# A change to a kernel

A Trainium2 kernel in raw Bass. Each change is traced through the code before it is run; then its result is given, and at the end why.

## The inputs

From the reference program:

~~~python
D_MODEL = 1024
BATCH = 1
SEQ = 256
DEPTH = 1
HEAD_DIM = 64
A_HEADS = 8
B_HEADS = 8
IDX_HEADS = 8
IDX_DIM = 64
DILATED_PATTERNS = ((128, 1), (512, 4), (2048, 16))
TOPK_MAX = 256
D_A = A_HEADS * HEAD_DIM
D_B = B_HEADS * HEAD_DIM
D_FF = ((8 * D_MODEL + 767) // 768) * 256
ROPE_THETA = 10000.0
RMS_EPS = 1e-6
BLOCK = 128
ATTN_SCALE = HEAD_DIM ** -0.5
IDX_SCALE = (IDX_DIM ** -0.5) * (IDX_HEADS ** -0.5)
IN_SPLITS = (D_A, D_A, D_A, D_B, HEAD_DIM, HEAD_DIM, IDX_HEADS * IDX_DIM, IDX_DIM, IDX_HEADS, D_MODEL, D_MODEL)
IN_OFFSETS = tuple(int(o) for o in np.cumsum(IN_SPLITS)[:-1])
D_IN = int(sum(IN_SPLITS))
MIX_WIDTH = D_MODEL
N_HEADS = (MIX_WIDTH // 2) // HEAD_DIM
N_KV_HEADS = 2
ATTN_WIDTH = N_HEADS * HEAD_DIM
KV_WIDTH = N_KV_HEADS * HEAD_DIM
CONV_CH = MIX_WIDTH - ATTN_WIDTH
CONV_GROUPS = CONV_CH // HEAD_DIM
CONV_W = 31
IN_WIDTH = ATTN_WIDTH + 2 * KV_WIDTH + 2 * CONV_CH
Q_BLOCK = 128
GRID_W = 64
ROPE_AXIS_DIM = HEAD_DIM // 2
def setup_inputs(seed=0):
    out = dict(first_inputs(seed))
    for name, value in second_inputs(seed + 1).items():
        if name != "x":
            out[name + "_2"] = value
    return out
def setup_inputs(seed=0):
    import zlib
    import numpy as np
    out = dict(_drawn_inputs(seed))
    spreads = {}
    factors = {'norm1_g_2': 3.384,
     'q_norm_g_2': 8.0,
     'k_norm_g_2': 8.0,
     'conv_b_2': 15.24,
     'conv_ln_g_2': 13.416,
     'conv_ln_b_2': 24.819,
     'norm2_g_2': 10.3,
     'final_g_2': 8.218}
    for name, (base, spread) in spreads.items():
        noise = np.random.default_rng([zlib.crc32(name.encode()), seed]).standard_normal(out[name].shape)
        drawn = base * np.exp(spread * noise) if base else spread * noise
        out[name] = __import__('jax').numpy.asarray(drawn.astype(out[name].dtype))
    for name, factor in factors.items():
        out[name] = (out[name] * factor).astype(out[name].dtype)
    return out
~~~

## The kernel

This version passes the check below. Parts that the changes do not touch are left out, as marked.

~~~python
from contextlib import ExitStack
import numpy as np
import concourse.bass as bass
from concourse import mybir
F32 = mybir.dt.float32
F32R = mybir.dt.float32r
U32 = mybir.dt.uint32
ALU = mybir.AluOpType
ACT = mybir.ActivationFunctionType
AX_X = mybir.AxisListType.X
P = 128
T = 256
TT = T // P
D = 1024
KD = D // P
HD = 64
NH = 8
FF = 2816
KF = FF // P
TOPK = 64
TAPS = 31
PAD = (TAPS - 1) // 2
POOL_TAPS = 17
PE_TAPS = 28
# ... lines 25 to 31 stand in the diff
NGATE = 2 * KD
CC = 4
EPS = 1e-6
NNORM = 6
TURNED = (0, 1, 3, 4)
SCALE = HD ** -0.5
IDX_SCALE = (HD ** -0.5) * (NH ** -0.5)
MASKED = -1e30
TAKEN = -3e38
GRAIN = 2048
POOL_CUTS = 4
RING = 3
GRANULES = (["qi0", "qi1", "small", "qb0", "qb1", "qa0", "qa1", "ka0", "ka1", "va0", "va1"]
# ... lines 45 to 52 left out
def slot_source(n):
# ... lines 54 to 57 left out
    i, first = int(i), n - int(i)
    if WIDE[kind]:
        return first + 2 * (i % 2), i // 2
    return first + 2 * (i // 2), i % 2
# ... lines 62 to 74 left out
C_ID, C_COS, C_SIN, C_ACOS, C_ASIN = 0, 128, 256, 384, 512
C_MEAN, C_IOTA, C_LOGC, C_CAUSAL = 640, 768, 784, 784 + 512
NCONST = 784 + 1024
G_NORM, G_QK, G_TAP, G_CONV, G_KEYS = 0, 32, 160, 160 + CC * TAPS, 160 + CC * TAPS + 3 * CC
NPARAM = G_KEYS + 2 * NKEY
def constants():
    c = np.zeros((P, NCONST), np.float32)
    c[:, C_ID:C_ID + P] = np.eye(P)
    half = HD // 2
# ... lines 84 to 86 left out
    for t in range(TT):
# ... lines 88 to 98 left out
        count = ((dist >= 0) & (dist <= P)).astype(np.int64)
        for dilation in (4, 16):
            count += (dist >= 0) & (dist % dilation == 0)
        c[:, C_LOGC + t * T:C_LOGC + (t + 1) * T] = np.where(count > 0, np.log(np.maximum(count, 1)), MASKED)
# ... lines 103 to 114 left out
    def plan(self, pool, name, bank=None):
# ... lines 116 to 121 left out
    def bank(self, name):
        return self.banks[self.at[name][0]]
# ... lines 124 to 138 left out
    def empty(self, ins, name, uses=1):
# ... lines 140 to 170 left out
        for half in range(2):
# ... lines 172 to 219 left out
    for half in range(2):
# ... lines 221 to 228 left out
        for half in range(2):
# ... lines 230 to 232 left out
        for half in range(2):
# ... lines 234 to 268 left out
        for half in range(2):
            ps.plan(None, ("mix", t, half), bank=(0, 1, 2, 5)[t * 2 + half])
def kernel_body(nc, x_in, stream, consts_in, params_in, norm_final, norm2_g, final_g,
                           peer_u, peer_v, out):
    with ExitStack() as ctx:
        def sb(name, shape, dt=F32):
            return ctx.enter_context(nc.sbuf_tensor(name, shape, dt))
        def sem(name):
            return ctx.enter_context(nc.semaphore(name))
# ... lines 278 to 324 left out
        u_rows = [at(f"u_row{i}", col, [P, D]) for i, col in enumerate(u_cols)]
        v_rows = [at(f"v_row{i}", col, [P, D]) for i, col in enumerate(v_cols)]
        assert RING == 3 and len(set(u_cols + v_cols)) == 4 * BATCHES
        assert r0 + 2048 + 128 + 256 <= x0
        X = at("residual", x0, [P, TT, D])
# ... lines 330 to 332 left out
        diag = at("diag", x0 + 2 * D, [P, ETOP, P])
# ... lines 334 to 337 left out
        hn = at("hn", x0 + 8 * D, [P, TT, D])
# ... lines 339 to 354 left out
        hot = full[:, 0, :].rearrange("p (w a b) -> p w a b", w=2, b=ETOP)
# ... lines 356 to 363 left out
        root = sb("root", [P, 2 * NNORM])
        rstd = sb("rstd", [P, 2 * NNORM])
# ... lines 366 to 378 left out
        s_top = sb("s_top", [P, 2, ETOP])
        s_idx = sb("s_idx", [P, 3, 2, ETOP], U32)
        c_top = sb("c_top", [P, 3, ETOP])
        c_best = at("c_best", c0 + 11 * ETOP, [P, ETOP])
        c_pos = sb("c_pos", [P, ETOP], U32)
        c_digit = sb("c_digit", [P, 2, ETOP], U32)
        c_part = sb("c_part", [P, 2, ETOP])
        expert = sb("expert", [P, 3, ETOP], U32)
        expert_v = at("expert_of_v", c0 + 8 * ETOP, [P, 3, ETOP], U32)
        c_scalars = sb("c_scalars", [P, 3, 3, 1])
        c_neg, c_sum, c_rs = (c_scalars[:, i] for i in range(3))
        c_exp = at("c_exp", c0, [P, 3, ETOP])
        dots = at("dots", c0 + 3 * ETOP, [P, 3, ETOP])
        gelu = at("gelu", c0 + 6 * ETOP, [P, ETOP])
        mixw = at("mixw", c0 + 7 * ETOP, [P, ETOP])
        ident = consts[:, C_ID:C_ID + P]
        mean_w = consts[:, C_MEAN:C_MEAN + P]
        iota = consts[:, C_IOTA:C_IOTA + 16]
        final_gain = consts[:, C_LOGC:C_LOGC + D]
# ... lines 398 to 408 left out
        ps = Psum(banks, filled, emptied)
# ... lines 410 to 419 left out
        final_done = sem("final_gain_in")
        merged_sum = sem("merged_sum")
        merged_high = sem("merged_high")
        root_done = sem("root_done")
# ... lines 424 to 442 left out
        dve_step = sem("dve_step")
# ... lines 444 to 459 left out
        best_expert = sem("best_expert")
        low_read = sem("low_part_of_wp0_read")
        first_experts = sem("first_half_of_experts")
        rstd_done = sem("token_rstd_done")
        u_free = sem("u_batches_free")
        v_free = sem("v_batches_free")
        u_in = [sem(f"u_in{m}") for m in range(BATCHES)]
        v_in = [sem(f"v_in{m}") for m in range(BATCHES)]
        experts_ready = sem("experts_ready")
        v_named = sem("experts_of_v_named")
# ... lines 470 to 478 stand in the diff
            return params[:, G_TAP + c * TAPS + tap:G_TAP + c * TAPS + tap + 1]
        def first_tap(eng, acc, c):
            return eng.tensor_scalar(acc, conv_in[:, c, 0:T], tap_weight(0, c),
                                     params[:, G_CONV + c:G_CONV + c + 1], ALU.mult, ALU.add)
        def next_tap(eng, out_ap, acc, tap, c):
            return eng.scalar_tensor_tensor(out_ap, conv_in[:, c, tap:tap + T], tap_weight(tap, c), acc, ALU.mult, ALU.add)
        def rows_of(rows, m):
            return rows[2 * m:2 * m + 2]
        def was_read(eng, n):
            name = GRANULES[n]
# ... lines 489 to 494 left out
        def _(sp):
            def load(n):
                r, source = n % RING, slot_source(n)
                if source is None:
                    sp.dma_start(raw[r][:, :], stream[n]).then_inc(weight_in[r], 16)
                    return
                first, half = source
                sp.dma_start(raw[r][:, :].rearrange("p (g n) -> p g n", g=2),
                             stream[first:first + 2, :, half * D:(half + 1) * D].rearrange("g p n -> p g n")).then_inc(weight_in[r], 16)
            sp.dma_start(X[:, 0, :], x_in[0:P, :]).then_inc(x_in_done[0], 16)
            sp.dma_start(consts[:, 0:P], consts_in[:, 0:P]).then_inc(ident_done, 16)
            sp.dma_start(X[:, 1, :], x_in[P:2 * P, :]).then_inc(x_in_done[1], 16)
            load(0)
            sp.dma_start(params[:, :], params_in).then_inc(consts_done, 16)
            load(1)
            sp.dma_start(consts[:, P:], consts_in[:, P:]).then_inc(tables_done, 16)
            load(2)
            def load_query(h):
                sp.dma_start(query_w[h][:, :], stream[NSPLIT + h]).then_inc(
                    weight_in[(NSPLIT + h) % RING] if h < RING else late_weight_in[h - RING], 16)
            for n in range(RING, NSPLIT):
                sp.wait_ge(split_done, n - RING + 1)
                load(n)
                if GRANULES[n] == "wp2":
                    ps.full(sp, ("conv", 3))
                    load_query(5)
            for h in range(RING):
                sp.wait_ge(split_done, NSPLIT + h - RING + 1)
                load_query(h)
            sp.wait_ge(conv_out, 2)
            for h in (6, 7):
                load_query(h)
            sp.wait_ge(low_read, 1)
# ... lines 528 to 538 stand in the diff
            mm = nc.tensor.matmul
            parts_read = [0]
            def mm3(out_ap, left, right, first, last, resumed=False):
                mm(out_ap, left[0], right[0], start=first, stop=False, skip_group_check=resumed)
                mm(out_ap, left[0], right[1], start=False, stop=False, skip_group_check=resumed)
                return mm(out_ap, left[1], right[0], start=False, stop=last, skip_group_check=resumed)
            def high_part(name):
                pe.wait_ge(high_done, GRANULES.index(name) + 1)
            def low_part(name):
                if name == LOW_ON_DVE:
# ... lines 549 to 565 left out
            everything = slice(None)
            def keep_warm(n, bank=y_bank):
                for _ in range(n):
                    mm(bank[:, 0:P], ident, ident, start=True, stop=True)
            def normed_turn(i):
                begin, between, end = BRIDGE[i]
                keep_warm(begin)
                for t, half in norm_pieces(i):
# ... lines 574 to 578 left out
                    for c in range(4):
                        k = 4 * half + c
                        ins = nc.tensor.transpose(bank[:, c * P:(c + 1) * P], xs[:, t, k * P:(k + 1) * P], ident)
# ... lines 582 to 591 left out
            def by_parts(name, ws, source, chunks, outs, shaped, first, last):
                def high_products(t):
                    if first:
                        ps.start(pe, outs[t])
                    out = shaped(outs[t])
                    for k, w in zip(chunks, ws[0]):
                        for x in source:
                            mm(out, x[:, k, t * P:(t + 1) * P], w, start=first and k == chunks[0] and x is source[0], stop=False)
                def low_products(t):
                    out = shaped(outs[t])
                    for k, w in zip(chunks, ws[1]):
                        ins = mm(out, source[0][:, k, t * P:(t + 1) * P], w, start=False, stop=last and k == chunks[-1])
# ... lines 604 to 609 left out
            def wide(name, source, outs, half, first, last):
# ... lines 611 to 613 left out
                return by_parts(name, ws, source, range(4 * half, 4 * half + 4), outs, shaped, first, last)
# ... lines 615 to 634 left out
            def channels(bank, c, w, col, source, chunks, first=0, beside=False):
                for k in chunks:
                    ins = mm3(bank[:, c * T:(c + 1) * T], cut(w, everything, k - first, slice(col, col + P)),
                              cut(source, everything, k), k == first and not beside, k == chunks[-1],
                              beside or chunks[0] > first)
# ... lines 640 to 647 left out
            def turn(source, name, n):
                bank = ps.start(pe, name)
                for c in range(n):
                    ins = nc.tensor.transpose(bank[:, c * P:(c + 1) * P], source(c), ident)
                ps.fill(ins, name)
            def turn_queries(name, b, count, tiles=range(TT)):
                for t in tiles:
                    pe.wait_ge(rotated_done, count + t)
# ... lines 656 to 836 left out
            def out_products(q, t, *parts):
                n, first, last = GRANULES.index(f"wp{q}"), q // 2 == 0, q // 2 == 1
                w_parts = [w[parts_slot(n)][:, :].rearrange("p (g k n) -> p k g n", g=2, k=4) for w in (w_hi, w_lo)]
                acc = ps.bank(("out2", t, q % 2))[:, :].rearrange("p (g n) -> p g n", g=2)
                for part in parts:
                    w = w_parts[part == "low weights"]
                    y = yT_lo if part == "low tokens" else yT_hi
                    for k in range(4):
                        ins = mm(acc, y[:, 4 * (q // 2) + k, t * P:(t + 1) * P], w[:, k], start=first and part == "high" and k == 0,
# ... lines 846 to 852 left out
            def turn_of_out(t, half):
# ... lines 854 to 856 left out
                for c in range(4):
                    k = 4 * half + c
                    ins = nc.tensor.transpose(bank[:, c * P:(c + 1) * P], X[:, t, k * P:(k + 1) * P], ident)
# ... lines 860 to 866 left out
            def query_of_tile(h, t, fresh=False, between=None):
# ... lines 868 to 870 left out
                for half in range(2):
                    if fresh:
                        ps.copied(pe, ("norm", 3, t, half))
                    for c in range(2):
                        if between and half == 0 and c == 1:
                            between()
                        for k in range(4 * half, 4 * half + 4):
                            ins = mm(bank[:, c * P:(c + 1) * P], w[:, k, c * P:(c + 1) * P], hT_whole[:, k, t * P:(t + 1) * P],
                                     start=c == 0 and k == 0, stop=k == KD - 1, skip_group_check=True)
                ps.fill(ins, name)
            def query_of_head(h):
                w = query_weights(h)
                bank = ps.start(pe, ("query", h))
                for c in range(2):
                    for k in range(KD):
                        ins = mm(bank[:, c * T:(c + 1) * T], w[:, k, c * P:(c + 1) * P], hT_whole[:, k, :], start=k == 0, stop=k == KD - 1)
                ps.fill(ins, ("query", h))
            def score_tile(bank, h, t, at):
                for i in range(2):
                    ins = mm(bank[:, at + i * NKEY:at + (i + 1) * NKEY], query[:, h % 2, i, t * P:(t + 1) * P], keysT[:, i, :],
# ... lines 891 to 939 left out
                        tile_scores(1, 1, freed=(match_done, 1))
                    else:
                        head_scores(m)
            def add_rows(accs, m, rows):
                for i, row in enumerate(rows):
                    for half in range(2):
                        ins = mm(accs[half][:, :], diag[:, 2 * m + i, :], row[:, half * 512:(half + 1) * 512],
                                 start=False, stop=True, skip_group_check=True)
                return ins
            for t in range(TT):
# ... lines 950 to 975 stand in the diff
            steps = [0]
            def settle(ins):
                steps[0] += 1
                ins.then_inc(act_step, 1)
                act.wait_ge(act_step, steps[0])
            warmed = [0]
            def warm(function):
                activation(spare[:, warmed[0]:warmed[0] + 1], consts[:, C_IOTA + 1:C_IOTA + 2], function)
                warmed[0] += 1
            def column(buf, n):
                return buf[:, n:n + 1]
            def square(source, t, half, n):
                settle(activation(full[:, 2 * t + half, :], source, ACT.Square, accum_out=sumsq[:, half, n:n + 1]))
            def first_part(n):
                settle(activation(column(var, n), sumsq[:, 0, n:n + 1], ACT.Copy, scale=1.0 / D, bias=EPS))
            def root_of_sums(n):
                activation(column(root, n), sumsq[:, 1, n:n + 1], ACT.Sqrt, scale=1.0 / D,
                           bias=column(var, n)).then_inc(root_done, 1)
            def norm_sums(i, name=None, halves=range(2)):
# ... lines 995 to 999 left out
                for t, half in [x for x in halves_in_order(name) if x[1] in halves]:
# ... lines 1001 to 1005 left out
                    square(X[:, t, half * 512:(half + 1) * 512], t, half, n)
                    if half == 0:
                        first_part(n)
                        continue
                    root_of_sums(n)
                if i == 0:
                    prepare("qi0", 0)
            def both_sums():
                warm(ACT.Sqrt)
                for t, half in halves_in_order("down"):
                    first, second = TT * 2 + t, TT * 3 + t
                    cols = slice(half * 512, (half + 1) * 512)
# ... lines 1018 to 1020 left out
                    square(X[:, t, cols], t, half, first)
                    if half == 0:
                        first_part(first)
                        settle(activation(column(var, second), sumsq[:, 0, first:first + 1], ACT.Copy, scale=EPS / D, bias=EPS * EPS))
                    else:
                        settle(activation(column(var, second), sumsq[:, 1, first:first + 1], ACT.Identity, scale=EPS / D,
                                          bias=column(var, second)))
                    act.wait_ge(gained, 2 * t + half + 1)
                    square(hn[:, t, cols], t, half, second)
                    if half == 0:
                        settle(activation(column(var, second), sumsq[:, 0, second:second + 1], ACT.Identity, scale=1.0 / D,
                                          bias=column(var, second)))
                    else:
                        root_of_sums(second)
                        root_of_sums(first)
            prepared = [0]
            def prepare(name, ahead=RING - 1):
                while prepared[0] <= min(GRANULES.index(name) + ahead, NSPLIT - 1):
# ... lines 1039 to 1045 left out
                    activation(w_hi[parts_slot(n)][:, :], raw[n % RING][:, :], ACT.Copy).then_inc(high_done, 1)
                    prepared[0] += 1
            def high_of_norm(i, halves=range(2)):
                for piece, (t, half) in enumerate(norm_pieces(i)):
# ... lines 1050 to 1052 left out
                    activation(hT_hi[:, 4 * half:4 * half + 4, t * P:(t + 1) * P],
                               ps.bank(("norm", i, t, half))[:, :].rearrange("p (c t) -> p c t", c=4), ACT.Copy).then_inc(ht_high, 1)
            def high_of_y(kind, base, t):
                bank = ps.full(act, ("y", kind, t))
                activation(yT_hi[:, base:base + 4, t * P:(t + 1) * P], bank[:, :].rearrange("p (c t) -> p c t", c=4),
                           ACT.Copy).then_inc(y_high, 1)
            def copy_turned(name, out_ap, scale=1.0):
                bank = ps.full(act, name)
                ps.empty(activation(out_ap, bank[:, :].rearrange("p (c t) -> p c t", c=4), ACT.Copy, scale=scale), name)
# ... lines 1062 to 1066 left out
            def attention(kind, index, base):
                todo = units(kind)
                for s in range(len(todo) + 1):
# ... lines 1070 to 1089 left out
                    if f is not None:
                        prepare(f"gate{f}")
                        bank = ps.full(act, ("gate", f))
                        ps.empty(activation(gates[:, 2 * f:2 * f + 2, :], bank[:, :].rearrange("p (c t) -> p c t", c=2),
                                            ACT.Copy), ("gate", f))
# ... lines 1095 to 1149 left out
            for c in range(KD):
                act.wait_ge(merged_sum, c + 1)
                activation(merged_hi[:, c, :], ps.bank(("up", c))[:, 0:T], ACT.Copy).then_inc(merged_high, 1)
# ... lines 1153 to 1158 left out
            def high_of_ff(j):
                act.wait_ge(ff_full, j + 1)
                activation(ff_hi[:, 2 * j:2 * j + 2, :], full[:, j % 4, :].rearrange("p (c t) -> p c t", c=2),
                           ACT.Copy).then_inc(ff_high, 1)
# ... lines 1163 to 1181 left out
            for n in range(2 * TT):
                t = n % TT
                name, cols = (("kv2", t), 2 * HD) if n < TT else (("q2", t), NH * HD)
# ... lines 1185 to 1188 left out
                activation(relu[:, n % 2, 0:cols], bank[:, 0:cols], ACT.Square).then_inc(head_sq_done, 1)
# ... lines 1190 to 1194 left out
                nh = cols // HD
# ... lines 1196 to 1198 left out
            ps.empty(activation(kT[:, :, :].rearrange("p w t -> p (w t)"), ps.full(act, name)[:, :], ACT.Copy), name)
# ... lines 1200 to 1205 left out
            for t in range(TT):
                mine = slice(t * P, (t + 1) * P)
# ... lines 1208 to 1210 left out
            for t in range(TT):
                mine = slice(t * P, (t + 1) * P)
                act.wait_ge(lnorm_done, t + 1)
                for c in range(CC):
                    ins = activation(conv_b[:, c, mine], conv_a[:, c, mine], ACT.Silu,
                                     bias=params[:, G_CONV + 2 * CC + c:G_CONV + 2 * CC + c + 1],
                                     scale=params[:, G_CONV + CC + c:G_CONV + CC + c + 1])
                settle(ins)
                activation(yT_hi[:, CC:2 * CC, mine], conv_b[:, :, mine], ACT.Copy).then_inc(conv_high, 1)
            act.dma_start(gain3, norm2_g).then_inc(gain2_done, 16)
            act.dma_start(final_gain, final_g).then_inc(final_done, 16)
            def sums_of_tile(t):
                n = TT * 4 + t
                for half in range(2):
                    ps.copied(act, ("out2", t, half))
                    square(X[:, t, half * 512:(half + 1) * 512], t, half, n)
                    if half == 0:
                        first_part(n)
                root_of_sums(n)
            def copy_query_tile(h, t):
                bank = ps.full(act, ("query", h, t))
                ps.empty(activation(query[:, h, :, t * P:(t + 1) * P], bank[:, 0:2 * P].rearrange("p (w t) -> p w t", w=2), ACT.Copy),
                         ("query", h, t))
            def copy_match_tile(h, t):
                bank = ps.full(act, ("match", h, t))
                act.wait_ge(rstd_done, t + 1)
                activation(match[:, t * NH + h, :], bank[:, 0:2 * NKEY], ACT.Copy, scale=column(rstd, TT * 4 + t)).then_inc(match_done, 1)
            def copy_query(h):
                bank = ps.full(act, ("query", h))
                ps.full(act, ("match", h - 2) if h > 3 else ("match", h - 2, 1))
                ps.empty(activation(query[:, h % 2, :, :], bank[:, :].rearrange("p (w t) -> p w t", w=2), ACT.Copy), ("query", h))
            def copy_match(h):
                bank = ps.full(act, ("match", h))
                for t in range(TT):
                    ins = activation(match[:, t * NH + h, :], bank[:, t * 2 * NKEY:(t + 1) * 2 * NKEY], ACT.Copy,
                                     scale=column(rstd, TT * 4 + t))
                ins.then_inc(match_done, 1 if h < NH - 1 else 1 + TT * NH)
            def expert_exp_and_gelu(g, b, first=False):
                act.wait_ge(experts_ready, g + 1)
                activation(c_exp[:, b, :], c_top[:, b, :], ACT.Exp, bias=c_neg[:, b, :], scale=column(rstd, TT * 4) if first else 1.0,
                           accum_out=c_sum[:, b, :]).then_inc(cexp_done, 1)
                act.wait_ge(u_free, g * BATCHES + 2 * BATCHES)
                activation(gelu[:, :], dots[:, b, :], ACT.Gelu_apprx_tanh).then_inc(gelu_done, 1)
            def diagonals(g, first=False):
                act.wait_ge(mixw_done, g + 1)
                for q in range(4):
                    if not first:
                        act.wait_ge(v_free, (g - 1) * BATCHES + (2 * q + 2))
                    for i in range(4 * q, 4 * q + 4):
                        ins = activation(diag[:, i, :], ident, ACT.Copy, scale=mixw[:, i:i + 1])
                    ins.then_inc(diag_done, 1)
# ... lines 1262 to 1271 left out
            for h in range(2, NH):
                copy_query(h)
                for m in scored_after(h):
                    if m == 1:
                        copy_match_tile(1, 1)
                    else:
                        copy_match(m)
                if h == 3:
                    expert_exp_and_gelu(0, 0, first=True)
                if h == 5:
                    diagonals(0, first=True)
            with act.Fori(1, TT * NH, 3) as g0:
                for i in range(3):
# ... lines 1285 to 1297 stand in the diff
            steps = [0]
            loop_step = dve.alloc_register("dve_loop_step")
            in_loop = [False]
            def step(ins):
                steps[0] += 1
                ins.then_inc(dve_step, 1)
            def step_done():
                if in_loop[0]:
                    dve.wait_ge(dve_step, loop_step)
                    dve.reg_add(loop_step, loop_step, 1)
                else:
                    dve.wait_ge(dve_step, steps[0])
            def settle(ins):
                step(ins)
                step_done()
            def column(buf, n):
                return buf[:, n:n + 1]
# ... lines 1315 to 1318 left out
            def norm_scale(n, done):
                dve.wait_ge(root_done, done)
                settle(v.reciprocal(column(rstd, n), column(root, n)))
            def scaled_tokens(t, source, n):
                for half in range(2):
                    cols = slice(half * 512, (half + 1) * 512)
                    v.tensor_scalar(xs[:, t, cols], source[:, t, cols], column(rstd, n), None, ALU.mult).then_inc(normed, 1)
            def norm(i):
                for t in range(TT):
                    n = TT * TURNED[i] + t
                    norm_scale(n, n + 1)
                    scaled_tokens(t, X, n)
# ... lines 1331 to 1344 left out
            def low_of_norm(i, half, t):
                name = ("norm", i, t, half)
                where = (slice(None), slice(4 * half, 4 * half + 4), slice(t * P, (t + 1) * P))
# ... lines 1348 to 1350 left out
            def residual(name, then=None, parts=None):
                for t, half in parts or halves_in_order(name):
                    bank = ps.full(dve, (name, t, half))
                    part = X[:, t, half * 512:(half + 1) * 512]
                    ps.empty(v.tensor_tensor(part, part, bank[:, :], ALU.add), (name, t, half))
                    if then:
                        ps.copied(dve, (name, t, half))
                        then(t, slice(half * 512, (half + 1) * 512))
            def rope(source, heads, t, out_ap):
# ... lines 1360 to 1366 left out
                if out_ap.shape == (P, n):
                    return v.tensor_tensor(out_ap, source, b, ALU.add)
                return v.tensor_tensor(out_ap, row(source, 2, n), row(b, 2, n), ALU.add)
# ... lines 1370 to 1394 left out
            def index_sum(n):
# ... lines 1396 to 1398 left out
                for i, h in enumerate(heads):
# ... lines 1400 to 1402 left out
                    else:
                        ins = v.scalar_tensor_tensor(score[:, t, 0:nk], part, wi[:, t, h:h + 1], score[:, t, 0:nk],
                                                     ALU.mult, ALU.add)
# ... lines 1406 to 1414 left out
            for t in range(TT):
                nk = (t + 1) * P
                settle(v.scalar_tensor_tensor(score[:, t, 0:nk], score[:, t, 0:nk], IDX_SCALE, table(C_CAUSAL, t, T)[:, 0:nk],
                                              ALU.mult, ALU.add))
# ... lines 1419 to 1432 left out
            def acc(c):
# ... lines 1434 to 1499 left out
            def conv_end():
# ... lines 1501 to 1503 left out
                v.tensor_tensor(conv_a[:, 2, :], conv_a[:, 2, :], conv_p[:, :], ALU.add).then_inc(parts_added, 1)
# ... lines 1505 to 1536 left out
            for c in range(KD):
# ... lines 1538 to 1543 left out
                v.tensor_tensor(bank[:, 0:T], bank[:, 0:T], other, ALU.add).then_inc(merged_sum, 1)
# ... lines 1545 to 1564 left out
            for t in range(TT):
                for w in range(2):
# ... lines 1567 to 1569 left out
                    last = v.tensor_tensor(four(turn_tab[:, t, 2 * w + 1, :]), four(table(C_ASIN, t)),
# ... lines 1571 to 1577 left out
            for i in range(4):
                cols = slice(i * 512, (i + 1) * 512)
# ... lines 1580 to 1582 left out
            def down_tile(t):
                residual("down", parts=[(t, 0), (t, 1)],
                         then=lambda t, cols: v.tensor_tensor(hn[:, t, cols], X[:, t, cols], gain2[:, cols], ALU.mult).then_inc(gained, 1))
# ... lines 1586 to 1598 left out
            dve.wait_ge(root_done, TT * 4)
# ... lines 1600 to 1603 left out
            def head_norm(n, bank, heads):
# ... lines 1605 to 1607 left out
                v.tensor_scalar(head_var[:, b, 0:heads], head_ss[:, b, 0:heads], 1.0 / HD, EPS, ALU.mult, ALU.add).then_inc(head_var_done, 1)
# ... lines 1609 to 1634 left out
            for t in range(TT):
# ... lines 1636 to 1644 left out
                v.tensor_tensor(rotated[:, 0, t, 0:2 * P].rearrange("p (h s w) -> p h s w", h=2, s=2), pair(a), pair(b),
                                ALU.add).then_inc(rotated_done, 1)
# ... lines 1647 to 1649 left out
            for t in range(TT):
# ... lines 1651 to 1655 left out
                v.tensor_tensor(rotated[:, 1, t, :], rotated[:, 1, t, :], tmp[:, 1, :], ALU.add).then_inc(rotated_done, 1)
# ... lines 1657 to 1687 left out
            def token_rstd(t):
                n = TT * 4 + t
                dve.wait_ge(root_done, n + 1)
                v.reciprocal(column(rstd, n), column(root, n)).then_inc(rstd_done, 1)
# ... lines 1692 to 1695 left out
            square = lambda ap: ap.rearrange("p (a b) -> p a b", a=ETOP)
# ... lines 1697 to 1699 left out
            def experts_of(cols, nth, ready):
# ... lines 1701 to 1709 left out
                v.scalar_tensor_tensor(expert[:, 0, cols], c_part[:, 0, cols], float(NKEY), c_part[:, 1, cols], ALU.mult,
                                       ALU.add).then_inc(ready, 1)
            def choose_eight():
# ... lines 1713 to 1719 left out
                v.scalar_tensor_tensor(expert[:, 0, 0:1], s_idx[:, 0, 0, 0:1], float(NKEY), s_idx[:, 0, 1, 0:1], ALU.mult,
                                       ALU.add).then_inc(best_expert, 1)
# ... lines 1722 to 1761 left out
            def best_experts(k, b):
# ... lines 1763 to 1765 left out
                if k == 1:
                    v.match_replace(cand[:, 1, :], c_best[:, 0:8], cand[:, 0, :], TAKEN)
                    return v.max_index(c_pos[:, 0:8], c_best[:, 0:8], cand[:, 0, :])
                if k == 2:
                    return v.max(c_best[:, 8:16], cand[:, 1, :])
                if k == 3:
                    return v.max_index(c_pos[:, 8:16], c_best[:, 8:16], cand[:, 1, :])
                if k == 4:
                    v.tensor_copy(c_top[:, b, :], c_best[:, :])
                    v.tensor_scalar(c_neg[:, b, :], c_best[:, 0:1], -1.0, None, ALU.mult)
# ... lines 1776 to 1782 left out
                return v.tensor_reduce(c_part[:, :, :], hot, AX_X, ALU.add)
            def name_experts(b):
                v.scalar_tensor_tensor(expert[:, b, :], c_part[:, 0, :], float(NKEY), c_part[:, 1, :], ALU.mult,
                                       ALU.add).then_inc(experts_ready, 1)
# ... lines 1787 to 1794 left out
            def dot_products(g, b, batches):
                for m in batches:
                    dve.wait_ge(u_in[m], g * PAIR_IN + PAIR_IN)
                    for i in range(2):
                        row_of_u = u_rows[2 * m + i][:, :]
                        ins = v.tensor_tensor_reduce(out=row_of_u, in0=row_of_u, in1=hn_tile[:, :], scale=1.0, scalar=0.0,
                                                     op0=ALU.mult, op1=ALU.add, accum_out=dots[:, b, 2 * m + i:2 * m + i + 1])
                    ins.then_inc(u_free, 1)
            def sum_of_exps(g, b):
                dve.wait_ge(cexp_done, g + 1)
                return v.reciprocal(c_rs[:, b, :], c_sum[:, b, :])
            def weights(g, b):
                dve.wait_ge(gelu_done, g + 1)
                if not (isinstance(g, int) and g == 0):
                    dve.wait_ge(diag_done, g * 4)
                v.scalar_tensor_tensor(mixw[:, :], c_exp[:, b, :], c_rs[:, b, :], gelu[:, :], ALU.mult,
                                       ALU.mult).then_inc(mixw_done, 1)
            def group(g, b, choice=True, weigh=True):
                other = (b + 2) % 3
                waiting = False
                for k in range(BATCHES):
                    if waiting:
                        step_done()
# ... lines 1818 to 1829 left out
                    if waiting:
                        step(ins)
                    dot_products(g, b, [k])
                if waiting:
                    step_done()
                if choice:
                    name_experts(other)
                if not (isinstance(g, int) and g < 2):
                    dve.wait_ge(v_in[BATCHES - 1], (g - 1) * PAIR_IN)
                name_v(b)
            v.memset(flag[:, :], 0.0).then_inc(u_free, BATCHES)
# ... lines 1841 to 1863 left out
            dot_products(0, 0, range(1, BATCHES))
# ... lines 1865 to 1875 left out
            with dve.Fori(0, TT, 1) as t:
                with dve.Fori(0, (NH - 2) // 3, 1) as q:
                    for i in range(3):
                        g = t * (NH - 2) + q * 3 + (2 + i)
                        dve.wait_ge(match_done, g + 5)
                        group(g, (2 + i) % 3)
                a_round = steps[0] - start
                dve.wait_ge(u_free, (t * (NH - 2) + NH) * BATCHES + BATCHES)
                settle(v.tensor_copy(hn_tile[:, :], hn[:, 1, :]))
            in_loop[0] = False
# ... lines 1886 to 1915 stand in the diff
                pool.wait_ge(high_done, n + 1)
                source = raw[r if from_raw is None else from_raw]
                step = cols // POOL_CUTS
                for i in range(POOL_CUTS):
                    cols = slice(i * step, (i + 1) * step)
                    ins = nc.gpsimd.tensor_tensor(w_lo[r][:, cols], source[:, cols], w_hi[r][:, cols].bitcast(F32), ALU.subtract)
                ins.then_inc(split_done, parts)
            def low_parts(begin, end):
                rounds = (end - begin) // RING
                with pool.Fori(0, rounds, 1) as q:
# ... lines 1926 to 1933 left out
            low_part(small, small % RING, cols=(KD - 1) * SMALL + T)
# ... lines 1935 to 1941 left out
            for tap in range(TAPS - POOL_TAPS, TAPS):
                first = tap == TAPS - POOL_TAPS
                if not first:
                    pool.wait_ge(pool_step, done)
                nc.gpsimd.tensor_scalar(conv_p[:, :] if first else conv_m[:, :], conv_in[:, 2, tap:tap + T], tap_weight(tap, 2),
                                        None, ALU.mult).then_inc(pool_step, 1)
                done += 1
                if not first:
                    pool.wait_ge(pool_step, done)
                    nc.gpsimd.tensor_tensor(conv_p[:, :], conv_p[:, :], conv_m[:, :], ALU.add).then_inc(pool_step, 1)
# ... lines 1952 to 1957 left out
            def gather(table_in, rows, arrived, b, m, last=None, pair=(0, 1)):
                named = expert if table_in is peer_u else expert_v
                for i in pair:
                    nc.gpsimd.indirect_dma_start(
                        rows[2 * m + i][:, :], None, table_in,
                        bass.IndirectOffsetOnAxis(ap=named[:, b, 2 * m + i:2 * m + i + 1], axis=0)).then_inc(arrived[m] if i == 0 or last is None else last, 16)
            def fetch_u(b, m, count):
                pool.wait_ge(u_free, count)
                gather(peer_u, u_rows, u_in, b, m)
            def fetch_v(b, m, count):
                pool.wait_ge(v_free, count)
                gather(peer_v, v_rows, v_in, b, m)
            def next_u(b, m):
                pool.wait_ge(u_free, u_count)
                pool.reg_add(u_count, u_count, 1)
                gather(peer_u, u_rows, u_in, b, m)
            def next_v(b, m):
                pool.wait_ge(v_free, v_count)
                pool.reg_add(v_count, v_count, 1)
                gather(peer_v, v_rows, v_in, b, m)
            pool.wait_ge(u_free, BATCHES)
            pool.wait_ge(best_expert, 1)
            gather(peer_u, u_rows, u_in, 0, 0, pair=(0,))
            pool.wait_ge(first_experts, 1)
            pool.wait_ge(part_read, PARTIAL.index("wp1") + 1)
            gather(peer_u, u_rows, u_in, 0, 0, pair=(1,))
            gather(peer_u, u_rows, u_in, 0, 1)
            ps.full(pool, ("out2", 1, 0))
            for m in range(2, BATCHES // 2):
                gather(peer_u, u_rows, u_in, 0, m)
            ps.full(pool, ("out2", 1, 1))
            pool.wait_ge(experts_ready, 1)
            for m in range(BATCHES // 2, BATCHES):
                gather(peer_u, u_rows, u_in, 0, m)
            def first_v(m):
                ps.full(pool, ("query", m, 1) if m < 2 else ("query", m))
                gather(peer_v, v_rows, v_in, 0, m)
# ... lines 1995 to 1998 left out
            for m in range(BATCHES):
                fetch_u(1, m, BATCHES + m + 1)
# ... lines 2001 to 2003 left out
            for m in range(BATCHES):
                fetch_u(2, m, 2 * BATCHES + m + 1)
# ... lines 2006 to 2011 left out
            pool.reg_mov(u_count, 3 * BATCHES + 1)
            pool.reg_mov(v_count, 1)
            with pool.Fori(0, (TT * NH - 4) // 3, 1):
                for i in range(3):
# ... lines 2016 to 2019 left out
                    for m in range(BATCHES):
                        next_v((1 + i) % 3, m)
                        next_u(i % 3, m)
            g = TT * NH - 1
            pool.wait_ge(v_named, g - 1)
            pool.wait_ge(experts_ready, g + 1)
            for m in range(BATCHES):
                fetch_v((g - 2) % 3, m, (g - 3) * BATCHES + m + 1)
                fetch_u(g % 3, m, g * BATCHES + m + 1)
            pool.wait_ge(v_named, g)
            for m in range(BATCHES):
                fetch_v((g - 1) % 3, m, (g - 2) * BATCHES + m + 1)
# ... lines 2032 to 2038 stand in the diff
def kernel(**inputs):
    import concourse.bacc as _bacc
    from concourse.bass_utils import run_bass_kernel_spmd as _run
    a = {k: np.asarray(x) for k, x in inputs.items()}
    w_in, w_in2 = a["w_in"][0], a["w_in_2"]
    ofs = np.cumsum([0, 512, 512, 512, 512, HD, HD, 512, HD, NH, D, D])
    qa, ka, va, qb, kb, vb, qi, ki, wi, ga, gb = [w_in[:, ofs[i]:ofs[i + 1]] for i in range(11)]
    chunked = lambda w: w.reshape(-1, P, w.shape[1]).transpose(1, 0, 2)
    granules = {}
    for name, w in (("qi", qi), ("qb", qb), ("qa", qa), ("ka", ka), ("va", va), ("wo", a["w_out"][0]), ("wp", a["w_out_2"]),
# ... lines 2049 to 2065 left out
    cols = lambda x: x.reshape(-1, P).T
    params = np.concatenate(
        [cols(a["norm_mix"]), cols(a["norm_ffn"]), cols(a["norm1_g_2"]), cols(a["norm2_g_2"]),
         np.broadcast_to(a["q_norm_g_2"], (P, HD)), np.broadcast_to(a["k_norm_g_2"], (P, HD)),
         a["conv_dw_2"][:, 0, :].T.reshape(CC, P, TAPS).transpose(1, 0, 2).reshape(P, CC * TAPS),
         cols(a["conv_b_2"]), cols(a["conv_ln_g_2"]), cols(a["conv_ln_b_2"]),
         a["peer_keys_2"].transpose(2, 0, 1).reshape(P, 2 * NKEY)], 1)
    arrays = {"x_in": a["x"].reshape(T, D), "stream": stream, "consts_in": constants(), "params_in": params,
              "norm_final": np.broadcast_to(a["norm_final"], (P, D)),
              "norm2_g": np.broadcast_to(a["norm2_g_2"], (P, D)), "final_g": np.broadcast_to(a["final_g_2"], (P, D)),
              "peer_u": a["peer_u_2"], "peer_v": a["peer_v_2"]}
# ... lines 2077 to 2085 left out
~~~

## The check

Each version is built for the chip and then run in the instruction-level simulator with its race detector on. The run must end, and the outputs must be finite and agree with the reference within bounds. A version can fail by a data race, a semaphore race, a deadlock, NaN or inf, wrong values, a read of memory that it has not written, or a refusal by the build. The simulator fills memory that was never written with NaN and refuses most reads of bytes that still belong to an earlier tile.

## Change 1, to the kernel above

~~~diff
--- before.py
+++ after.py
@@ -25,7 +25,8 @@
 TAPS_AT = (7, 3, 3, 3, 3, 3, 3, 3)
 TAP_BANK = (2, 0)
 NKEY = 128
-SHARE = (2, 4, 6, 7)
+SHARE = (1, 3, 5)
+SHARE_BEFORE = (1, 3, 5, 7)
 BATCHES = 8
 PAIR_IN = 2 * 16
 ETOP = 16
@@ -470,9 +471,12 @@
         cexp_done = sem("cexp_done")
         gelu_done = sem("gelu_done")
         mixw_done = sem("mixw_done")
+        mixed = sem("tile_1_mixed")
         diag_done = sem("diag_done")
-        share_done = sem("share_done")
         last_in = sem("last_row_in")
+        split_in = sem("odd_row_of_split_pair_in")
+        tile1_out = sem("tile_1_out_done")
+        tile1_rstd = sem("tile_1_rstd_done")
         fout_done = sem("fout_done")
         out_done = sem("out_done")
         def tap_weight(tap, c):
@@ -528,11 +532,15 @@
             load_query(4)
             sp.wait_ge(part_read, PARTIAL.index("wp0") + 1)
             load_query(3)
-            for t in range(TT):
-                for half in range(2):
-                    cols = slice(half * 512, (half + 1) * 512)
-                    sp.wait_ge(fout_done, 2 * t + half + 1)
-                    sp.dma_start(out[t * P:(t + 1) * P, cols], X[:, t, cols]).then_inc(out_done, 16)
+            sp.wait_ge(last_in, 16)
+            for half in range(2):
+                cols = slice(half * 512, (half + 1) * 512)
+                sp.wait_ge(fout_done, half + 1)
+                sp.dma_start(out[0:P, cols], X[:, 0, cols]).then_inc(out_done, 16)
+            for half in (1, 0):
+                cols = slice(half * 512, (half + 1) * 512)
+                sp.wait_ge(tile1_out if half == 0 else fout_done, 1 if half == 0 else 3)
+                sp.dma_start(out[P:2 * P, cols], X[:, 1, cols]).then_inc(out_done, 16)
             sp.wait_ge(out_done, 2 * 16 * TT)
         @block.tensor
         def _(pe):
@@ -950,26 +958,34 @@
                 accs = [ps.start(pe, ("mix", t, half)) for half in range(2)]
                 for half in range(2):
                     mm(accs[half][:, :], ident, X[:, t, half * 512:(half + 1) * 512], start=True, stop=True)
-                with pe.Fori(t * NH, (t + 1) * NH - t, 1) as g:
+                with pe.Fori(t * NH, (t + 1) * NH - 2 * t, 1) as g:
                     for m in range(BATCHES):
                         pe.wait_ge(v_in[m], g * PAIR_IN + PAIR_IN)
                         if m % 2 == 0:
                             pe.wait_ge(diag_done, g * 4 + (m // 2 + 1))
                         add_rows(accs, m, rows_of(v_rows, m)).then_inc(v_free, 1)
+            g = TT * NH - 2
+            for m in range(0, BATCHES, 2):
+                pe.wait_ge(v_in[m], (g + 1) * PAIR_IN)
+                pe.wait_ge(diag_done, g * 4 + (m // 2 + 1))
+                add_rows(accs, m, rows_of(v_rows, m)).then_inc(v_free, 2)
             g = TT * NH - 1
-            pe.wait_ge(diag_done, 4 * (g + 1))
-            for m in range(BATCHES - 1):
+            for m in range(BATCHES - 2):
                 if m not in SHARE:
+                    pe.wait_ge(diag_done, g * 4 + (m // 2 + 1))
                     pe.wait_ge(u_in[m], (g + 2) * PAIR_IN)
                     add_rows(accs, m, rows_of(u_rows, m))
-            pe.wait_ge(last_in, 16)
-            for half in range(2):
+            pe.wait_ge(diag_done, 4 * (g + 1))
+            def add_half(slot, half):
                 cols = slice(half * 512, (half + 1) * 512)
-                mm(accs[half][:, :], diag[:, ETOP - 1, :], u_rows[ETOP - 1][:, cols], start=False, stop=True, skip_group_check=True)
-                if half == 0:
-                    pe.wait_ge(share_done, 1)
-                mm(accs[half][:, :], ident, hn[:, 0, cols], start=False, stop=True,
-                   skip_group_check=True).then_inc(v_free, BATCHES // 2)
+                return mm(accs[half][:, :], diag[:, slot, :], u_rows[slot][:, cols], start=False, stop=True, skip_group_check=True)
+            for slot, arrived, count in ((ETOP - 4, u_in[BATCHES - 2], (g + 1) * PAIR_IN + 16),
+                                         (ETOP - 2, u_in[BATCHES - 1], (g + 1) * PAIR_IN + 16), (ETOP - 1, last_in, 16)):
+                pe.wait_ge(arrived, count)
+                for half in range(2):
+                    ins = add_half(slot, half)
+                    if slot == ETOP - 1:
+                        ins.then_inc(v_free, BATCHES // 2)
         @block.scalar
         def _(act):
             activation = nc.scalar.activation
@@ -1285,13 +1301,20 @@
                     expert_exp_and_gelu(g0 + i, (1 + i) % 3)
                     diagonals(g0 + i)
             warm(ACT.Sqrt)
-            for t in range(TT):
-                for half in range(2):
-                    act.wait_ge(v_free, BATCHES * NH * (t + 1) - (BATCHES // 2 if t and half == 0 else 0))
-                    square(ps.bank(("mix", t, half))[:, :], t, half, TT * 5 + t)
-                    if half == 0:
-                        first_part(TT * 5 + t)
-                root_of_sums(TT * 5 + t)
+            act.wait_ge(v_free, BATCHES * NH)
+            for half in range(2):
+                square(ps.bank(("mix", 0, half))[:, :], 0, half, TT * 5)
+                if half == 0:
+                    first_part(TT * 5)
+            root_of_sums(TT * 5)
+            for half in range(2):
+                act.wait_ge(mixed, half + 1)
+                square(X[:, 1, half * 512:(half + 1) * 512], 1, half, TT * 5 + 1)
+                if half == 0:
+                    first_part(TT * 5 + 1)
+            root_of_sums(TT * 5 + 1)
+            act.wait_ge(tile1_rstd, 1)
+            activation(X[:, 1, 0:512], hn[:, 1, 0:512], ACT.Copy, scale=column(rstd, TT * 5 + 1)).then_inc(tile1_out, 1)
         @block.vector
         def _(dve):
             v = nc.vector
@@ -1886,30 +1909,49 @@
             steps[0] = start + TT * (a_round * ((NH - 2) // 3) + 1)
             for g in (TT * NH - 2, TT * NH - 1):
                 group(g, g % 3, choice=False)
+            mixw_before = c_best
+            settle(v.tensor_copy(mixw_before[:, :], mixw[:, :]))
             settle(sum_of_exps(TT * NH - 1, (TT * NH - 1) % 3))
             weights(TT * NH - 1, (TT * NH - 1) % 3)
             dve.wait_ge(mixw_done, TT * NH)
             acc = hn[:, 0, :]
+            def add_share(weight, row_of_v, slot, first=False):
+                w = weight[:, slot:slot + 1]
+                if first:
+                    settle(v.tensor_scalar(acc, row_of_v, w, None, ALU.mult))
+                else:
+                    settle(v.scalar_tensor_tensor(acc, row_of_v, w, acc, ALU.mult, ALU.add))
+            for m in SHARE_BEFORE:
+                dve.wait_ge(v_in[m], (TT * NH - 1) * PAIR_IN)
+                for slot in (2 * m, 2 * m + 1):
+                    add_share(mixw_before, v_rows[slot][:, :], slot, first=slot == 2 * SHARE_BEFORE[0])
             for m in SHARE:
-                dve.wait_ge(u_in[m], TT * NH * PAIR_IN + (PAIR_IN if m < BATCHES - 1 else 16))
-                for i in range(2 if m < BATCHES - 1 else 1):
-                    w, row_of_v = mixw[:, 2 * m + i:2 * m + i + 1], u_rows[2 * m + i][:, :]
-                    if m == SHARE[0] and i == 0:
-                        ins = v.tensor_scalar(acc, row_of_v, w, None, ALU.mult)
-                    else:
-                        ins = v.scalar_tensor_tensor(acc, row_of_v, w, acc, ALU.mult, ALU.add)
-                    if m == SHARE[-1]:
-                        ins.then_inc(share_done, 1)
-                    else:
-                        settle(ins)
-            dve.wait_ge(final_done, 16)
-            for t in range(TT):
-                n = TT * 5 + t
-                norm_scale(n, n + 1)
-                for half in range(2):
-                    cols = slice(half * 512, (half + 1) * 512)
-                    v.scalar_tensor_tensor(X[:, t, cols], ps.bank(("mix", t, half))[:, :], column(rstd, n), final_gain[:, cols],
-                                           ALU.mult, ALU.mult).then_inc(fout_done, 1)
+                dve.wait_ge(u_in[m], (TT * NH + 1) * PAIR_IN)
+                for slot in (2 * m, 2 * m + 1):
+                    add_share(mixw, u_rows[slot][:, :], slot)
+                if m == SHARE[0]:
+                    dve.wait_ge(final_done, 16)
+                    norm_scale(TT * 5, TT * 5 + 1)
+                    for half in range(2):
+                        cols = slice(half * 512, (half + 1) * 512)
+                        v.scalar_tensor_tensor(X[:, 0, cols], ps.bank(("mix", 0, half))[:, :], column(rstd, TT * 5), final_gain[:, cols],
+                                               ALU.mult, ALU.mult).then_inc(fout_done, 1)
+            dve.wait_ge(split_in, 16)
+            add_share(mixw, u_rows[ETOP - 3][:, :], ETOP - 3)
+            n = TT * 5 + 1
+            for half in range(2):
+                cols = slice(half * 512, (half + 1) * 512)
+                dve.wait_ge(v_free, BATCHES * NH * TT - (BATCHES // 2 if half == 0 else 0))
+                v.tensor_tensor(X[:, 1, cols], ps.bank(("mix", 1, half))[:, :], acc[:, cols], ALU.add).then_inc(mixed, 1)
+            dve.wait_ge(mixed, 2)
+            for half in range(2):
+                cols = slice(half * 512, (half + 1) * 512)
+                step(v.tensor_tensor(hn[:, 1, cols], X[:, 1, cols], final_gain[:, cols], ALU.mult))
+            step_done()
+            dve.wait_ge(root_done, n + 1)
+            v.reciprocal(column(rstd, n), column(root, n)).then_inc(tile1_rstd, 1)
+            dve.wait_ge(tile1_rstd, 1)
+            v.tensor_scalar(X[:, 1, 512:1024], hn[:, 1, 512:1024], column(rstd, n), None, ALU.mult).then_inc(fout_done, 1)
         @block.gpsimd
         def _(pool):
             def low_part(n, r, from_raw=None, cols=GRAIN, parts=1):
@@ -2032,7 +2074,7 @@
             pool.wait_ge(v_named, g + 1)
             for m in range(BATCHES):
                 pool.wait_ge(u_free, (g + 1) * BATCHES + m + 1)
-                gather(peer_v, u_rows, u_in, g % 3, m, last_in if m == BATCHES - 1 else None)
+                gather(peer_v, u_rows, u_in, g % 3, m, {BATCHES - 2: split_in, BATCHES - 1: last_in}.get(m))
 def _blocks(w, n):
     k = w.shape[0] // P
     return [w[:, i:i + n].reshape(k, P, n).transpose(1, 0, 2).reshape(P, k * n) for i in range(0, w.shape[1], n)]
~~~

### Trace

1. The diff, hunk by hunk.
 - Constants: `SHARE = (1, 3, 5)`, new `SHARE_BEFORE = (1, 3, 5, 7)`.
 - Semaphores: adds `mixed`, `split_in`, `tile1_out`, `tile1_rstd`; removes `share_done`.
 - SP: output stores wait for `last_in`, then run tile 0, tile 1 half 1, tile 1 half 0.
 - PE: group 14 peeled with even batches only; group 15 gets per-quarter diagonal waits, single slots 12, 14, 15, and no `hn` product.
 - ACT: tile 0 squares from PSUM, tile 1 squares from `X`, then writes X[:,1,0:512].
 - DVE: saves `mixw` in `c_best`; adds the rows of group 14's odd batches and seven rows of group 15 into hn[:,0]; new tail.
 - Pool: the odd row of batch 6 signals `split_in`.

2. Is every row counted once? Groups run 0..15. The PE loop for t=0 is 0..7, and for t=1 is 8..13. In group 14, PE takes m=0,2,4,6 and DVE takes 1,3,5,7. In group 15, PE takes m=0,2,4 (slots 0,1,4,5,8,9), then 12, 14, 15. DVE takes m=1,3,5 (2,3,6,7,10,11) and `ETOP - 3` = 13. All sixteen slots appear exactly once.

3. `v_free` by hand: 64 after tile 0 and 112 after group 13. Group 14 adds 2 four times: 114, 116, 118, 120. Slot 15 then gives 124 and 128. `diagonals(15)` waits for (g-1)*8+2q+2 = 114, 116, 118, 120, so each quarter of `diag` is overwritten only after its even batch was multiplied. The odd batch's diagonals have no reader in group 14. PE group 14 needs `diag_done` 57..60, which come before ACT's group 15, so there is no cycle.

4. Group 15 on PE: waits 61, 62, 63, then 64, against one increment per quarter. Slots 0,1 are in q=0, 4,5 in q=1, and 8,9 in q=2. These match.

5. Gather counts. u_in[m] holds 16*32=512 after the u rows of group 15. Batches 0..5 gain 32, so 544 = (g+2)*32 = (TT*NH+1)*32. Batches 6 and 7 gain 16 from the even row, giving 528 = (g+1)*32+16, which PE waits for. Their odd rows go to `split_in` (slot 13) and `last_in` (slot 15). The two last waits each cover one DMA with its full 16, as the Trainium skill's page "DMA: Bandwidth & Descriptors" requires. The 512 was already consumed by DVE's dot products before Pool passed `u_free` 128+m+1. No mixed fill remains.

6. Could v_rows of group 14 be overwritten while DVE reads those of the odd batches? They arrive at v_in[m]=15*32=480, which DVE waits for. Group 15's v rows go into `u_rows`, so no later gather targets `v_rows`. Whether full[:,1..3] aliases a v row cannot be seen. ACT's square of tile 0 may now overlap those reads; the allocation lines are left out.

7. Saved weights: `settle(v.tensor_copy(mixw_before[:, :], mixw[:, :]))`. c_best sits at c0+11*16, past `expert_v` (c0+8*16 to c0+11*16), and both last groups have choice=False, so nothing rewrites it. Is the source fenced? mixw of group 14 is written by `weights`, apparently within group 15, incrementing `mixw_done` to 15. No wait for 15 stands before the copy. The page "VectorE: DVE Perf Modes" says that a same-engine read after write needs a semaphore or one intervening operation. Dot products and `name_v` normally intervene. Whether a `step_done` also follows `weights` depends on left-out lines of `group`. This stays open as the main risk. The later overwrite by weights(15) is after the settled copy and `diag_done` 60, and its own read follows `mixw_done` 16.

8. Accumulator hn[:,0]: the first write is at slot 2 of SHARE_BEFORE, by `first=slot == 2 * SHARE_BEFORE[0]`. Every step settles, so the in-place chain is ordered. The operands are SBUF rows with [P,1] scalars, as legal as the earlier share.

9. Tile 0 output: ACT waits 64, squares banks 0 and 1, and raises root_done to 11. DVE waits 11 before reading them. PE is then writing banks 2 and 5. X[:,0] was read by PE before 64, so DVE's write is ordered. `final_done` is awaited before the first use of `final_gain`.

10. Tile 1: DVE waits 124 for bank 2 and 128 for bank 5. While bank 2 is read, PE's remaining product targets bank 5, so no collision arises. Each add has one PSUM input and one SBUF input. `mixed` 1 and 2 release ACT's squares of X, and DVE's own wait for 2 covers its reads of X. The hn[:,1] products are two steps followed by `step_done`; the earlier hn_tile copy from hn[:,1] is settled.

11. Last writes. root_done reaches 12, then `tile1_rstd` releases both engines. ACT reads hn[:,1,0:512], complete since `step_done`, and writes X[:,1,0:512], whose readers (DVE products, its own settled square) are done. DVE writes the other half after root_done 12, which follows ACT's square of it. The column of `rstd` is fenced for DVE by its own wait.

12. SP: fout_done 1, 2 for tile 0 and 3 for tile 1 half 1; tile1_out 1 for half 0. out_done ends at 64. `last_in` depends on Pool and earlier counts, and no engine but SP waits for the output stores, so no cycle arises. No printed wait on `share_done` is left.

13. Weighing: the row partition, counts, banks and tail handshakes all close on printed lines. The riskiest new access is the copy of `mixw` without a wait for 15. What separates it from its writer is the intervening dot products and possibly a step wait in unseen lines. A data race there, or at an alias of `full`, is the alternative. The forecast leans to a pass, with limited confidence.

Verdict before the run: it passes the check (chance of passing: 60 in 100).

### Result

The version failed with a data race.

~~~text
RaceCondition: Single-core race (core 0)
READ(mixw_143) without proper synchronization with prior op WRITE(mixw_143) which is DVE instruction #1440, but this READ is only synchronized with DVE instructions through #1435.
Prior Instruction I-6752 : DVE TensorScalarPtr wait:S[diag_done]>=56 out=[dt.float32@mixw_143_set:[[16, 128], [1, 16]]] in=[dt.float32@c_exp_140_set+32:[[48, 128], [1, 16]], dt.float32@c_scalars_set+8:[[9, 128], [1, 1]], dt.float32@gelu_142_set:[[16, 128], [1, 16]]] op0=AluOpType.mult reverse0=False op1=AluOpType.mult reverse1=False apply_transpose=False is_tensor_scalar_addr=False is_scalar_tensor_tensor=True is_tensor_tensor_scan=False negate_second_output=False  update:S[mixw_done]++1
Current Instruction I-6764 : DVE TensorCopy out=[dt.float32@c_best_138_set:[[16, 128], [1, 16]]] in=[dt.float32@mixw_143_set:[[16, 128], [1, 16]]]  update:S[dve_step]++1
~~~

## Trying a fix

Step 7 found it. Instruction 1440 is group 14's `weights` write, marked by `diag_done>=56`; the copy is synchronized only through 1435. Intervening instructions do not help. The repair supplies the missing wait for `mixw_done` 15 directly before the copy, the sole unfenced new `mixw` read.

~~~diff
--- before.py
+++ after.py
@@ -1911,4 +1911,5 @@
                 group(g, g % 3, choice=False)
             mixw_before = c_best
+            dve.wait_ge(mixw_done, TT * NH - 1)
             settle(v.tensor_copy(mixw_before[:, :], mixw[:, :]))
             settle(sum_of_exps(TT * NH - 1, (TT * NH - 1) % 3))
~~~

Group 14's `weights` raises `mixw_done` to 15, and `weights` of group 15 comes later in DVE order, so the wait is met and orders exactly the reported pair. It adds no increment and no cycle. The existing wait for 16 still covers the later reads. A second fault could remain where ACT's `full` squares might alias `v_rows` on left-out lines; the other new handshakes close on printed counts, so a pass is likely. Chance of passing: 80 in 100.

The patched version passed the check.

The pass confirms that a wait for 15 covers the reported pair and that no later fault stopped this run; the patched version was not run on a chip. It cures the fault and keeps the whole change. "Intervening instructions do not help" holds for the race detector; the page cited in step 7 reports that one intervening DVE operation removed the stale read.

## Why change 1 failed

The rule that decides the case is the checker's: a DVE read needs a wait or an explicit drain that covers the earlier DVE write, and, as its message shows, queue order does not count. Before the change, `dve.wait_ge(mixw_done, TT * NH)` stood ahead of every printed DVE read of `mixw`.

On a chip, at least the two dot products of `dot_products(g, b, [k])` intervene, because the printed tail of `group` after its loop holds no call to `weights`. Harm is therefore unlikely (not run). The same page says that AWS's compiler still asks for a semaphore.

The trace in hindsight. Step 7 found the exact pair and wrote that "No wait for 15 stands before the copy", then let "Dot products and `name_v` normally intervene" soften it. Step 13 forecast a pass on that and on "possibly a step wait". The assumption was that an intervening operation satisfies the race detector, as it did in the page's chip measurement.

Printed code argued against this. The new code keeps the wait for `TT * NH` between `weights` and DVE's own use of `mixw` for group 15, but gives the read of group 14's weights no counterpart. `weights` never calls `step`, so `dve_step` does not count its write. A later counted step could have covered it, but the message shows that none did.

Step 13's other candidate, the alias of `full`, raised no fault in the patched version. The counts in steps 3 to 5 and 12 recount correctly.

To carry over. When a change adds a read on the engine that wrote the buffer, find the semaphore that the last write increments and require, before the read, a wait for at least the count that this write brings, a wait on an increment that another engine made after waiting for that count, a wait that covers a later counted compute instruction of that engine, or an explicit drain. Intervening Vector operations may spare the chip but did not satisfy this race detector.
